# A change to a kernel

A Trainium2 kernel in raw Bass. Each change is traced through the code before it is run; then its result is given, and at the end why.

## The inputs

From the reference program:

~~~python
D_MODEL = 1024
BATCH = 1
SEQ = 512
DEPTH = 2
N_MIXERS = 2
N_A = (DEPTH + 1) // 2
N_B = DEPTH // 2
D_FF = 2816
LRU_WIDTH = D_MODEL
LRU_HEADS = 16
LRU_HEAD_DIM = LRU_WIDTH // LRU_HEADS
LRU_C = 8.0
CONV_WIDTH = 4
SG_WIDTH = D_MODEL
SG_HEADS = 8
SG_HEAD_DIM = SG_WIDTH // SG_HEADS
CHUNK = 128
NORM_EPS = 1e-6
DEPTH_2 = 1
N_MEM = 256
BRANCH_W = D_MODEL // 2
N_BRANCH = 3
MIX_W = N_BRANCH * BRANCH_W
FOX_HD = 64
FOX_HEADS = BRANCH_W // FOX_HD
FOX_W = FOX_HEADS * FOX_HD
Q_BLOCK = 128
FOX_FBIAS_OFFSET = 3.0
S5_W = BRANCH_W
S5_GROUP = 16
S5_GROUPS = S5_W // S5_GROUP
S5_STATE = 64
HG_DK = 128
HG_DV = 128
HG_HEADS = BRANCH_W // HG_DV
HG_W = HG_HEADS * HG_DV
HG_CHUNK = 64
X_HEADS = 4
X_HD = D_MODEL // X_HEADS
D_FF_2 = ((8 * D_MODEL + 3 * 256 - 1) // (3 * 256)) * 256
IN_SIZES = (FOX_W, FOX_W, FOX_W, FOX_HEADS, S5_W, HG_HEADS * HG_DK, HG_HEADS * HG_DK, HG_W, HG_W, N_BRANCH * D_MODEL)
IN_COLS = sum(IN_SIZES)
EPS = 1e-6
_drawn_inputs = setup_inputs
def setup_inputs(seed=0):
    out = dict(first_inputs(seed))
    for name, value in second_inputs(seed + 1).items():
        if name != "x":
            out[name + "_2"] = value
    return out
def setup_inputs(seed=0):
    import zlib
    import numpy as np
    out = dict(_drawn_inputs(seed))
    spreads = {}
    factors = {'rec_gate_a_b': 8.0,
     'rec_gate_x_b': 8.0,
     'sg_v_norm': 3.046,
     'norm_mix_2': 4.662,
     'fox_qnorm_2': 8.0,
     'fox_knorm_2': 8.0,
     's5_a_re_2': 64.0,
     's5_a_im_2': 39.04,
     's5_b_re_2': 53.048,
     's5_b_im_2': 54.656,
     's5_c_re_2': 52.592,
     's5_c_im_2': 55.256,
     's5_log_dt_2': 43.128,
     's5_b_glu_2': 64.0,
     'hg_onorm_2': 8.0,
     'norm_x_2': 8.0,
     'norm_mem_2': 8.0,
     'x_qnorm_2': 8.0,
     'x_knorm_2': 8.0,
     'norm_ffn_2': 15.226}
    for name, (base, spread) in spreads.items():
        noise = np.random.default_rng([zlib.crc32(name.encode()), seed]).standard_normal(out[name].shape)
        drawn = base * np.exp(spread * noise) if base else spread * noise
        out[name] = jnp.asarray(drawn.astype(out[name].dtype))
    for name, factor in factors.items():
        out[name] = (out[name] * factor).astype(out[name].dtype)
    return out
~~~

## The kernel

This version passes the check below. Parts that the changes do not touch are left out, as marked.

~~~python
from contextlib import ExitStack
import numpy as np
import concourse.bass as bass
from concourse import mybir
P = 128
T = 512
D = 1024
KD = D // P
FF = 2816
KF = FF // P
NMEM = 256
EPS = 1e-6
RING = 4
UNIT = 8 * P
AHEAD = 3
# ... lines 16 to 39 left out
        self.name, self.src, self.widths, self.bodies = name, src, widths, bodies
        self.per = len(widths)
        self.n = self.per * bodies
        self.results, self.base, self.rbase = results, base, rbase
# ... lines 44 to 46 left out
        self.sem, self.n = sem, 0
# ... lines 48 to 51 left out
def each_body(eng, n, body):
    if n == 1:
        body(0)
    else:
        with eng.Fori(0, n) as b:
            body(b)
LAST = {"ffn0": "down0", "rec": "rec_out", "ffn1": "down1", "ffn2": "down2", "sgu": "sg_out", "ffn3": "down3", "first": "down3", "yfox": "s5_in", "ys5": "merge01", "yhg": "merge01", "mix": "w_out", "xattn": "xo"}
def build(nc, io, stop=None):
    ctx = ExitStack()
    layers = {}
    order = []
    def layer(name, dram, widths, bodies, results, cols=None):
        base = order[-1].base + order[-1].n if order else 0
        rbase = order[-1].rbase + order[-1].results if order else 0
        def src(b, i):
# ... lines 67 to 69 left out
            rows = len(widths) // (KF * P // UNIT + 1)
            return io[dram][bass.ds((b * rows + row) * P, P), c0:c1]
        order.append(Layer(name, src, widths, bodies, results, base, rbase))
        layers[name] = order[-1]
# ... lines 74 to 106 left out
    base = -(-nc.sbuf_base // 64) * 64
    cursor = [base]
    def place(name, shape, dt=F32, at=None):
        size = int(np.prod(shape[1:])) * mybir.dt.size(dt)
        off = cursor[0] if at is None else at
        t = nc.alloc_sbuf_tensor_at(name, list(shape), dt, offset=off)
        if at is None:
            cursor[0] += -(-size // 32) * 32
        return t
    x = place("x_res", [P, KD, T])
    xg_hi = place("xg_hi", [P, KD, T], F32R)
    xg_lo = place("xg_lo", [P, KD, T], F32R)
# ... lines 119 to 123 left out
    sq = place("sq", [P, 2, T])
    ss = place("ss", [P, T])
    rstd = place("rstd", [P, T])
    par = place("par", [P, NPAR])
    ones = place("ones", [P, P])
    eps = place("eps", [P, 1])
# ... lines 130 to 133 left out
    ident = place("ident", [P, P])
    aux = cursor[0]
# ... lines 136 to 139 left out
    KB = 1024
# ... lines 141 to 159 left out
    bank = [ctx.enter_context(nc.psum_tensor(f"bank{i}", [P, T], F32)) for i in range(8)]
    R = work + 48 * KB
# ... lines 162 to 196 left out
    hq = place("hq", [P, 12, T], at=R)
# ... lines 198 to 204 left out
    memx = place("memx", [P, KD, NMEM], at=R)
    mem_hi = place("mem_hi", [P, KD, NMEM], F32R, at=R + 8 * KB)
    mem_lo = place("mem_lo", [P, KD, NMEM], F32R, at=R + 16 * KB)
    kx = place("kx", [P, KD, NMEM], at=R + 24 * KB)
    vx = place("vx", [P, 2, D], at=R + 32 * KB)
    msq = place("msq", [P, KD, NMEM], at=R + 24 * KB)
    qx = place("qx", [P, KD, T], at=work)
# ... lines 212 to 224 stand in the diff
    w_loaded = [sem(f"w_loaded{r}") for r in range(RING)]
    w_hi_ready, w_lo_ready = sem("w_hi_ready"), sem("w_lo_ready")
    unit_used = sem("unit_used")
    taken = sem("taken")
    x_in, par_in, ones_set = sem("x_in"), sem("par_in"), sem("ones_set")
    xg_hi_ready, xg_lo_ready = sem("xg_hi_ready"), sem("xg_lo_ready")
# ... lines 231 to 249 left out
        sem(n) for n in ("qk_sq", "qk_ss", "qk_std", "qk_rstd", "qk_spread", "qk_scaled"))
    ff_mm, ff_z, ff_ln, negc_step, negc_ready = (sem(n) for n in ("ff_mm", "ff_z", "ff_ln", "negc_step", "negc_ready"))
    att_s, att_nmax, att_exp, att_p, att_t, att_tc, att_o = (
        sem(n) for n in ("att_s", "att_nmax", "att_exp", "att_p", "att_t", "att_tc", "att_o"))
    fox_hi, fox_lo = sem("fox_hi"), sem("fox_lo")
    s5_act, s5_dve, s5_zero, s5_bprod, s5_bbar, s5_cx_ready, s5_bx_ready, s5_bt_mm, s5_bt_ready, iota_in = (
        sem(n) for n in ("s5_act", "s5_dve", "s5_zero", "s5_bprod", "s5_bbar", "s5_cx_ready", "s5_bx_ready", "s5_bt_mm", "s5_bt_ready", "iota_in"))
    s5_turn, s5_rot, s5_drive, s5_step, s5_prod, s5_nprod, s5_ymm, s5_y = (
        sem(n) for n in ("s5_turn", "s5_rot", "s5_drive", "s5_step", "s5_prod", "s5_nprod", "s5_ymm", "s5_y"))
    z_ready, z_hi_ready, z_lo_ready, glu_z, glu_sig, glu_out, s5_hi, s5_lo = (
        sem(n) for n in ("z_ready", "z_hi_ready", "z_lo_ready", "glu_z", "glu_sig", "glu_out", "s5_hi", "s5_lo"))
    levels_in, levels_ready, hg_zero, hg_key, hg_silu, hg_ln, hg_cum = (
        sem(n) for n in ("levels_in", "levels_ready", "hg_zero", "hg_key", "hg_silu", "hg_ln", "hg_cum"))
    hg_diff, hg_exp, hg_fac, hg_score, hg_sel, hg_dec = (
        sem(n) for n in ("hg_diff", "hg_exp", "hg_fac", "hg_score", "hg_sel", "hg_dec"))
    hg_kt, hg_ktc, hg_update, hg_state, hg_o, hg_osq, hg_oss, hg_std, hg_y, hg_hi, hg_lo = (
        sem(n) for n in ("hg_kt", "hg_ktc", "hg_update", "hg_state", "hg_o", "hg_osq", "hg_oss", "hg_std", "hg_y", "hg_hi", "hg_lo"))
    gate_tanh, merge_step, m_hi_ready, m_lo_ready = (
# ... lines 268 to 275 stand in the diff
    block = ctx.enter_context(nc.Block())
    def f32(ap):
        return ap.bitcast(F32)
    def tile(t, i):
        return t[:, bass.ds(i, 1), :].rearrange("p a t -> p (a t)")
    def col(name, i=0):
        return par[:, bass.ds(i + PARAMS[name], 1)]
# ... lines 283 to 294 left out
    def split_hi(act, L, b, i):
        if i >= L.per:
            b, i = b + 1, i - L.per
        if isinstance(b, int) and b == L.bodies:
            at = order.index(L) + 1
            if at == len(order):
                return
            L, b = order[at], 0
        r, w = i % RING, L.widths[i]
        act.wait_ge(w_loaded[r], b * (16 * L.per // RING) + 16 * (L.base // RING + i // RING + 1))
        if not (L.base == 0 and isinstance(b, int) and b == 0 and i < RING):
            act.wait_ge(unit_used, b * L.per + (L.base + i + 1 - RING))
        act.activation(w_hi[:, r, 0:w], w_stage[:, r, 0:w], ACT.Copy).then_inc(w_hi_ready, 1)
    def act_bodies(act, L, work=None, only=None):
        def body(b):
            for i in range(L.per):
                split_hi(act, L, b, i + AHEAD)
                if work is not None:
                    work(b, i)
        if only is not None:
            body(only)
            return
        if L.bodies > 1:
            each_body(act, L.bodies - 1, body)
        body(L.bodies - 1)
# ... lines 320 to 336 left out
    def project_unit(pe, L, b, i, hi, lo, ready=None, width=T):
        r = i % RING
        pe.wait_ge(w_lo_ready, b * L.per + (L.base + i + 1))
        pe.wait_ge(taken, b * L.per + max(L.rbase + i + 1 - RING, 0))
        for k in range(KD):
            if i == 0 and ready is not None:
                pe.wait_ge(ready[0], ready[1] + k + 1)
            mm = three_passes(pe, bank[r][:, 0:width], r, k, hi[:, k, :], lo[:, k, :], k == 0, k == KD - 1)
        mm.then_inc(unit_used, 1)
    def pe_project(pe, L, hi, lo, ready, after_first=None, width=T):
        def body(b):
            for i in range(L.per):
                project_unit(pe, L, b, i, hi, lo, ready, width)
        if after_first is None:
            each_body(pe, L.bodies, body)
        else:
            body(0)
            after_first()
            if L.bodies > 2:
                with pe.Fori(1, L.bodies) as b:
                    body(b)
            else:
                body(1)
    def pe_tokens_unit(pe, L, b, i, hi, lo, ntt=4):
# ... lines 361 to 373 left out
    def pe_project_tokens(pe, L, hi, lo, ntt=4):
        def body(b):
            for i in range(4):
                pe_tokens_unit(pe, L, b, i, hi, lo, ntt)
        if ntt == RING:
            each_body(pe, L.bodies, body)
        else:
            for b in range(L.bodies):
                body(b)
    def split_count(q):
        return KD * (q - (q > FINAL))
# ... lines 385 to 419 left out
    def pe_ffn(pe, i, q):
        U, L = layers[f"up{i}"], layers[f"down{i}"]
        pe_project(pe, U, xg_hi, xg_lo, (xg_lo_ready, split_count(q)), after_first=lambda: None)
# ... lines 423 to 435 left out
    def act_ffn(act, i):
        U = layers[f"up{i}"]
# ... lines 438 to 445 left out
    def dve_ffn(dve, i):
        U = layers[f"up{i}"]
# ... lines 448 to 517 left out
        act_chain(act, act.activation(u, u, ACT.Exp, scale=-1.0))
    def pe_rec(pe, q):
        R, Y, L = layers["rec_r"], layers["rec_y"], layers["rec_out"]
        pe_project(pe, R, xg_hi, xg_lo, (xg_lo_ready, split_count(q)), after_first=lambda: pe_norm_sum(pe, q) if False else None)
# ... lines 522 to 530 left out
        pe_project(pe, Y, xg_hi, xg_lo, None, after_first=gates)
        pe_project(pe, L, yh_hi, yh_lo, (yh_lo_ready, 0))
    def dve_rec(dve):
        R, Y = layers["rec_r"], layers["rec_y"]
# ... lines 535 to 576 left out
    def act_rec(act):
        R, Y = layers["rec_r"], layers["rec_y"]
        act_bodies(act, R)
        act_bodies(act, Y, only=0)
# ... lines 581 to 584 left out
        act_bodies(act, Y, only=1)
# ... lines 586 to 608 left out
        def split(m):
            act.wait_ge(yh_done, m + 1)
            act.activation(tile(yh_hi, m), tile(hs, m), ACT.Copy).then_inc(yh_hi_ready, 1)
# ... lines 612 to 617 left out
    def pe_sgu(pe, q):
        V, U, L = layers["sg_v"], layers["sg_u"], layers["sg_out"]
# ... lines 620 to 633 left out
    def dve_sgu(dve):
        V, U = layers["sg_v"], layers["sg_u"]
# ... lines 636 to 669 left out
    def act_sgu(act):
        V, U = layers["sg_v"], layers["sg_u"]
# ... lines 672 to 724 left out
    def pe_mix_a(pe):
        QK, V, S = layers["fox_qk"], layers["fox_v"], layers["s5_in"]
# ... lines 727 to 751 left out
    def dve_mix_a(dve):
        QK, V, S = layers["fox_qk"], layers["fox_v"], layers["s5_in"]
# ... lines 754 to 788 left out
    def act_mix_a(act):
        QK, V, S = layers["fox_qk"], layers["fox_v"], layers["s5_in"]
# ... lines 791 to 801 left out
        act_chain(act, act.activation(l, l, ACT.Exp, scale=-1.0))
        act.activation(l, l, ACT.Ln, bias=1.0).then_inc(ff_ln, 1)
# ... lines 804 to 826 left out
        act.activation(s5v(8), s5v(5), ACT.Sin, scale=0.5).then_inc(s5_act, 1)
# ... lines 828 to 870 left out
    FOX_STEPS = 32
# ... lines 872 to 874 left out
    def pe_fox(pe):
# ... lines 876 to 879 left out
        def scores(n):
            h, qi, keys = n // 4, n % 4, fox_keys(n)
            o, out = 64 * (h % 2), bank[4 + n % 2]
            if n >= 2:
                pe.wait_ge(att_exp, n - 1)
            pe.matmul(out[:, 0:keys], qk[o:o + 64, h // 2, qi * P:keys], qk[o:o + 64, 4 + h // 2, 0:keys],
                      start=True, stop=False)
            pe.matmul(out[:, 0:keys], sel8_r[:, h, :], negc_hi[:, 0:keys], start=False, stop=False)
            pe.matmul(out[:, 0:keys], sel8_r[:, h, :], negc_lo[:, 0:keys], start=False, stop=False)
            pe.matmul(out[:, qi * P:keys], ident_r[:], causal_r[:], start=False, stop=True).then_inc(att_s, 1)
        def transposes(n):
            pe.wait_ge(att_p, n + 1)
            if n >= 2:
                pe.wait_ge(att_tc, n - 1)
            for kb in range(n % 4 + 1):
                mm = pe.transpose(fox_tr[n % 2][:, kb * P:(kb + 1) * P], prob[:, n % 3, kb * P:(kb + 1) * P], ident[:])
            mm.then_inc(att_t, 1)
        def outputs(n):
            h, qi, pair = n // 4, n % 4, n // 8
            if n % 8 == 0 and pair >= 2:
                pe.wait_ge(fox_lo, pair - 1)
            pe.wait_ge(att_tc, n + 1)
            o = 64 * (h % 2)
            for kb in range(qi + 1):
                mm = pe.matmul(fox_o[pair % 2][o:o + 64, qi * P:(qi + 1) * P], vtok[:, kb, h * 64:(h + 1) * 64],
                               probT[:, n % 2, kb * P:(kb + 1) * P], start=kb == 0, stop=kb == qi)
            mm.then_inc(att_o, 1)
# ... lines 907 to 913 left out
    def dve_fox(dve):
        def row_max(n):
            dve.wait_ge(att_s, n + 1)
            dve_chain(dve, dve.reduce_max(att_m[:, n:n + 1], bank[4 + n % 2][:, 0:fox_keys(n)], AX.X, negate=True))
            dve.tensor_scalar(att_m[:, n:n + 1], att_m[:, n:n + 1], 0.125, None, ALU.mult).then_inc(att_nmax, 1)
        def scale(n):
            p = prob[:, n % 3, 0:fox_keys(n)]
            dve.wait_ge(att_exp, n + 1)
            dve_chain(dve, dve.reciprocal(att_l[:, n:n + 1], att_l[:, n:n + 1]))
            dve.tensor_scalar(p, p, att_l[:, n:n + 1], None, ALU.mult).then_inc(att_p, 1)
# ... lines 924 to 932 left out
    def act_fox(act):
        def exps(n):
            keys = fox_keys(n)
            act.wait_ge(att_nmax, n + 1)
            if n >= 3:
                act.wait_ge(att_t, n - 2)
            act.activation(prob[:, n % 3, 0:keys], bank[4 + n % 2][:, 0:keys], ACT.Exp, bias=att_m[:, n:n + 1],
                           scale=0.125, accum_out=att_l[:, n:n + 1]).then_inc(att_exp, 1)
        def copies(n):
            keys = fox_keys(n)
            act.wait_ge(att_t, n + 1)
            if n >= 2:
                act.wait_ge(att_o, n - 1)
            act.activation(probT[:, n % 2, 0:keys], fox_tr[n % 2][:, 0:keys], ACT.Copy).then_inc(att_tc, 1)
# ... lines 947 to 955 left out
    def pe_s5(pe):
        QFG, V = layers["hg_qfg"], layers["hg_v"]
        def outputs(t):
            j = 32 * (t % 4)
            out = bank[6 + (t // 4) % 2][j:j + 32, :]
            if t >= 8 and t % 4 == 0:
                pe.wait_ge(s5_y, t // 4 - 1)
            for n, (c, ready, count, product) in enumerate((
                    (0, s5_nprod, t + 1, ubuf[:]), (0, s5_prod, 3 * t + 1, gbuf[:]),
                    (1, s5_prod, 3 * t + 2, sq[:, 0, :]), (1, s5_prod, 3 * t + 3, sq[:, 1, :]))):
                pe.wait_ge(ready, count)
                mm = pe.matmul(out, s5_cx[:, c, t, :], product, start=n == 0, stop=n == 3)
            mm.then_inc(s5_ymm, 1)
# ... lines 969 to 993 left out
    def pool_s5(pool):
        QFG, V = layers["hg_qfg"], layers["hg_v"]
        def split(u):
            split_lo_unit(pool, *((QFG, u // 4, u % 4) if u < 12 else (V, 0, u - 12)))
        split(0)
        split(1)
        for t in range(16):
# ... lines 1001 to 1005 left out
            pool.tensor_tensor(sq[:, 0, :], gr, sin, ALU.mult).then_inc(s5_prod, 1)
            pool.wait_ge(s5_step, 6 * t + 6)
            pool.tensor_tensor(sq[:, 1, :], gi, cos, ALU.mult).then_inc(s5_prod, 1)
            if t + 2 < 16:
                split(t + 2)
    def dve_s5(dve):
        QFG, V = layers["hg_qfg"], layers["hg_v"]
        def turns(t):
# ... lines 1014 to 1016 left out
            dve_chain(dve, dve.tensor_scalar(turn[:], iota[:], tok, ROUND, ALU.mult, ALU.add))
            dve_chain(dve, dve.tensor_scalar(turn[:], turn[:], ROUND, None, ALU.subtract))
            dve.scalar_tensor_tensor(turn[:], iota[:], tok, turn[:], ALU.mult, ALU.subtract).then_inc(s5_turn, 1)
# ... lines 1020 to 1030 stand in the diff
            dve.wait_ge(s5_rot, 4 * t + 4)
            if t >= 2:
                dve.wait_ge(s5_prod, 3 * t - 3)
# ... lines 1034 to 1056 left out
        for t in range(4):
            dve.wait_ge(unit_used, V.base + 4)
# ... lines 1059 to 1063 left out
    def act_s5(act):
        QFG, V = layers["hg_qfg"], layers["hg_v"]
        act.dma_start(iota[:], io["c_iota"]).then_inc(iota_in, 16)
        act.dma_start(levels_f[:], io["c_levels"]).then_inc(levels_in, 16)
        act.preload_act_table(ACT.Sin)
        def rots(t):
# ... lines 1070 to 1074 left out
            act.activation(sin, turn[:], ACT.Sin, scale=TURN).then_inc(s5_rot, 1)
            act.activation(cos, turn[:], ACT.Sin, scale=TURN / 2).then_inc(s5_rot, 1)
            act.wait_ge(s5_rot, 4 * t + 2)
            act.activation(cos, cos, ACT.Square).then_inc(s5_rot, 1)
            act.wait_ge(s5_rot, 4 * t + 3)
            act.activation(cos, cos, ACT.Copy, scale=-2.0, bias=1.0).then_inc(s5_rot, 1)
        rots(0)
        def work(b, i):
# ... lines 1083 to 1095 stand in the diff
        act.wait_ge(levels_in, 16)
        act.activation(hm[:].rearrange("p l t -> p (l t)"), levels_f[:], ACT.Copy).then_inc(levels_ready, 1)
        for i in range(4):
# ... lines 1099 to 1101 left out
        for i in range(4):
            act.wait_ge(z_ready, i + 1)
            act.activation(y1_hi[:, i, :], su[:, i, :], ACT.Copy).then_inc(z_hi_ready, 1)
    def dve_z(dve):
        for i in range(4):
            dve.wait_ge(z_hi_ready, i + 1)
            dve.tensor_tensor(y1_lo[:, i, :], su[:, i, :], f32(y1_hi[:, i, :]), ALU.subtract).then_inc(z_lo_ready, 1)
# ... lines 1109 to 1117 left out
    def pe_merge_gate(pe, b, p, i):
        L, u, r, _ = triple(b, p)
        pe.wait_ge(w_lo_ready, L.base + u + i + 1)
        pe.wait_ge(taken, L.rbase + r + i + 1 - RING)
# ... lines 1122 to 1125 left out
        L, u, r, _ = triple(b, p)
# ... lines 1127 to 1134 left out
    gate_buf = (gbuf, ubuf)
    def dve_merge_gate(dve, b, p, i):
        L, u, r, _ = triple(b, p)
        if i == 0:
            dve.wait_ge(taken, L.rbase + r)
            if b:
                dve.wait_ge(merge_step, 2 * (4 * (b - 1) + p))
        dve.wait_ge(unit_used, L.base + u + i + 1)
        dve.tensor_tensor(gate_buf[i][:], bank[i][:], rstd[:], ALU.mult).then_inc(taken, 1)
    def dve_merge_branch(dve, b, p):
        L, u, r, n = triple(b, p)
# ... lines 1146 to 1154 left out
    def act_merge_split(act, b, p, i):
        L, u, r, _ = triple(b, p)
        split_hi(act, L, 0, u + i + AHEAD)
    def act_merge_gate(act, b, p, i):
        L, u, r, _ = triple(b, p)
# ... lines 1160 to 1175 left out
        L = layers["merge01"]
# ... lines 1177 to 1185 left out
    def dve_glu(dve):
        L = layers["merge01"]
        dve.wait_ge(taken, L.rbase + GLU_RESULT)
        for i in range(4):
            buf = gate_buf[i % 2][:]
            dve.wait_ge(unit_used, L.base + GLU_UNIT + i + 1)
# ... lines 1192 to 1196 left out
        for i in range(4):
            dve.wait_ge(s5_hi, i + 1)
            dve.tensor_tensor(y1_lo[:, i, :], su[:, i, :], f32(y1_hi[:, i, :]), ALU.subtract).then_inc(s5_lo, 1)
    def act_glu(act):
        L = layers["merge01"]
        for i in range(4):
            split_hi(act, L, 0, GLU_UNIT + i + AHEAD)
            act.wait_ge(taken, L.rbase + GLU_RESULT + i + 1)
            buf = gate_buf[i % 2][:]
            act.activation(buf, buf, ACT.Sigmoid, bias=col("s5_b_glu_2", i)).then_inc(glu_sig, 1)
        act.wait_ge(unit_used, L.base + GLU_UNIT + 4)
        for i in range(4):
            act.wait_ge(glu_out, i + 1)
            act.activation(y1_hi[:, i, :], su[:, i, :], ACT.Copy).then_inc(s5_hi, 1)
    m_hi = place("m_hi", [P, KD, T], F32R, at=work)
    m_lo = place("m_lo", [P, KD, T], F32R, at=work + 16 * KB)
    x_gain = {"k": "x_knorm_2", "q": "x_qnorm_2"}
    def act_load_mem(act):
# ... lines 1215 to 1224 stand in the diff
        act.wait_ge(mem_ss, 1)
        act.activation(rstd_m[:], bank[4][:, 0:NMEM], ACT.Sqrt, bias=eps[:], scale=1.0 / D).then_inc(mem_std, 1)
        act.wait_ge(mem_ss, 2)
        act.activation(rcol_m[:], bank[5][:, 0:2], ACT.Sqrt, bias=eps[:], scale=1.0 / D).then_inc(mem_std, 1)
    def dve_mem(dve):
        for k in range(KD):
            dve.wait_ge(mem_hi_ready, k + 1)
            dve.scalar_tensor_tensor(mem_lo[:, k, :], memx[:, k, :], col("norm_mem_2", k), f32(mem_hi[:, k, :]),
                                     ALU.mult, ALU.subtract).then_inc(mem_lo_ready, 1)
        dve.wait_ge(mem_std, 1)
        dve.reciprocal(rstd_m[:], rstd_m[:]).then_inc(mem_rstd, 1)
        dve.wait_ge(mem_std, 2)
        dve.reciprocal(rcol_m[:], rcol_m[:]).then_inc(mem_rstd, 1)
        dve.wait_ge(mem_rstd, 2)
    def pe_mem(pe):
# ... lines 1240 to 1243 left out
        for t in range(2):
            for k in range(KD):
                mm = pe.matmul(bank[5][:, t:t + 1], msq[:, k, t * P:(t + 1) * P], ones[:, 0:1], start=k == 0, stop=k == KD - 1)
        mm.then_inc(mem_ss, 1)
    def pe_e(pe):
        K, V, O = layers["xk"], layers["xv"], layers["w_out"]
        pe_merge_branch(pe, 2, 0)
        pe_triple(pe, 2, 1)
        pe_mem(pe)
# ... lines 1253 to 1261 stand in the diff
        dve_triple(dve, 2, 1)
        dve_mem(dve)
        dve_triple(dve, 2, 2)
        dve_triple(dve, 2, 3)
        def k_tiles(b):
            for mm in range(4):
                m = b * 4 + mm
                dve.wait_ge(unit_used, b * 4 + (K.base + mm + 1))
# ... lines 1270 to 1272 left out
        for m in range(KD):
            dve.wait_ge(m_hi_ready, m + 1)
            dve.scalar_tensor_tensor(m_lo[:, m, :], merged[:, m, :], 0.5, f32(m_hi[:, m, :]), ALU.mult, ALU.subtract).then_inc(m_lo_ready, 1)
        def v_tiles(b):
            for t in range(2):
                dve.wait_ge(unit_used, b * 4 + (V.base + 4))
# ... lines 1279 to 1285 stand in the diff
        act_triple(act, 2, 1)
        act_mem(act)
        act_triple(act, 2, 2)
        act_triple(act, 2, 3)
        for m in range(KD):
            act.wait_ge(merge_step, KD + m + 1)
            if m == 0:
# ... lines 1293 to 1426 stand in the diff
    hsc, kdT = sq[:, 0, :], sq[:, 1, :]
    def chunks(ap):
        return ap.rearrange("p (n t) -> p n t", t=P)
    def hg_q(h):
        return hq[:, h, :]
    def hg_b(h):
        return hq[:, 4 + h, :]
# ... lines 1434 to 1450 stand in the diff
        for n in range(4):
            c = slice(n * P, (n + 1) * P)
            dve.tensor_tensor_scan(hg_b(h)[:, c], ones[:], ss[:, c], 0.0, ALU.mult, ALU.add).then_inc(hg_cum, 1)
# ... lines 1454 to 1462 left out
    def dve_hg_difference(dve, h, l):
        e, b = hg_e(h, l), hg_b(h)
        if h == 0 and l == 0:
            dve.wait_ge(hg_cum, 4 * HEADS)
# ... lines 1467 to 1586 left out
    def act_hg_square(act, h):
        act.wait_ge(hg_o, h + 1)
        if h:
            act.wait_ge(hg_y, h)
        act.activation(ss[:], bank[4][:], ACT.Square).then_inc(hg_osq, 1)
    def pe_hg_sum(pe, h):
        pe.wait_ge(hg_osq, h + 1)
        pe.matmul(bank[5][:], ones[:], ss[:], start=True, stop=True).then_inc(hg_oss, 1)
    def act_hg_std(act, h):
        act.wait_ge(hg_oss, h + 1)
        act.activation(ss[:], bank[5][:], ACT.Sqrt, bias=eps[:], scale=1.0 / P).then_inc(hg_std, 1)
# ... lines 1598 to 1602 left out
    def act_hg_split(act, h):
        act.wait_ge(hg_y, h + 1)
        if h == 0:
            L, u, _, _ = triple(0, 1)
            act.wait_ge(unit_used, L.base + u + 3)
        act.activation(y0_hi[:, h, :], hg_g(h), ACT.Copy).then_inc(hg_hi, 1)
# ... lines 1609 to 1614 left out
        at = sum(SHARE[:h])
# ... lines 1616 to 1630 left out
    def pe_hg(pe):
# ... lines 1632 to 1634 left out
        for h in range(HEADS):
# ... lines 1636 to 1651 left out
            pe_hg_keys(pe, h)
            pe_share(pe, share(h, 4))
# ... lines 1654 to 1661 stand in the diff
        dve_glu(dve)
        dve_hg_difference(dve, 0, 0)
        dve_hg_difference(dve, 0, 1)
        for h in range(HEADS):
# ... lines 1666 to 1694 left out
            if h + 1 < HEADS:
                dve_hg_difference(dve, h + 1, 0)
                dve_hg_difference(dve, h + 1, 1)
            dve_share(dve, share(h, 4))
            dve_hg_state(dve, h)
# ... lines 1700 to 1708 stand in the diff
        act_glu(act)
        act.preload_act_table(ACT.Exp)
        act_hg_exp(act, 0, 0)
        act_hg_exp(act, 0, 1)
        for h in range(HEADS):
# ... lines 1714 to 1733 left out
            if h + 1 < HEADS:
                act_hg_exp(act, h + 1, 0)
                act_hg_exp(act, h + 1, 1)
            act_share_split(act, share(h, 4))
# ... lines 1738 to 1750 stand in the diff
    @block.sync
    def _(sp):
        sp.dma_start(par[:], io["params"]).then_inc(par_in, 16)
        for k in range(KD):
            sp.dma_start(x[:, k, :], io["xT"][k * P:(k + 1) * P, :]).then_inc(x_in, 16)
        sp.dma_start(ident[:], io["c_ident"]).then_inc(ident_in, 16)
        sp_rec(sp)
        for L in order:
# ... lines 1759 to 1762 left out
        if dbg:
            sp.wait_ge(dbg[0], 4)
            for j in range(8):
                sp.dma_start(io["outT"][j * P:(j + 1) * P, :], f32(dbg[1 + j // 4][:, j % 4, :])).then_inc(out_stored, 16)
            sp.wait_ge(out_stored, 16 * KD)
            return
        L = order[-1]
        sp.wait_ge(taken, L.rbase + L.results)
        for k in range(KD):
            sp.dma_start(io["outT"][k * P:(k + 1) * P, :], x[:, k, :]).then_inc(out_stored, 16)
        sp.wait_ge(out_stored, 16 * KD)
    @block.gpsimd
    def _(pool):
        pool.memset(ones[:], 1.0).then_inc(ones_set, 1)
        pool.memset(eps[:], EPS).then_inc(ones_set, 1)
        pool.memset(gate_w[:], 0.0).then_inc(gate_w_zero, 1)
        for L in order:
# ... lines 1780 to 1924 left out
def columns(w, order=None):
    k, m = w.shape
    u = w.reshape(k // P, P, m // P, P).transpose(2, 1, 0, 3)
    if order is not None:
        u = u[order]
    return np.ascontiguousarray(u).reshape(m, k)
# ... lines 1931 to 1936 left out
def layout(a):
# ... lines 1938 to 1967 left out
    part = {}
    at = 0
    for name, n in (("fq", 512), ("fk", 512), ("fv", 512), ("ff", 8), ("su", 512), ("hq", 512), ("hf", 512), ("hi", 512),
                    ("hg", 512), ("gl", 3 * D)):
        part[name] = w[:, at:at + n]
        at += n
    out["fox_qk"] = columns(np.concatenate([part["fq"], part["fk"]], axis=1))
    out["fox_v"], out["hg_v"] = token_blocks(part["fv"]), token_blocks(part["hi"])
# ... lines 1976 to 1982 stand in the diff
        gate = columns(part["gl"][:, b * D:(b + 1) * D]).reshape(4, 2, P, UNIT)
        branch = columns(wb[b * 512:(b + 1) * 512]).reshape(4, 2, P, 512).transpose(0, 2, 1, 3).reshape(4, 1, P, UNIT)
        merge.append(np.concatenate([gate, branch], axis=1))
    glu = np.zeros((4, P, UNIT), np.float32)
    glu[:, :, :UNIT // 2] = columns(a["s5_w_glu_2"][0]).reshape(4, P, UNIT // 2)
    out["merge01"] = np.concatenate([t.reshape(-1, UNIT) for t in (merge[0][2:], glu, merge[0][:2], merge[1])])
    out["merge2"] = merge[2].reshape(-1, UNIT)
    for c in ("re", "im"):
        out[f"s5_b_{c}"] = np.ascontiguousarray(a[f"s5_b_{c}_2"][0].reshape(16, 2, 64, 16).transpose(1, 2, 0, 3)).reshape(P, 256)
        out[f"s5_c_{c}"] = np.ascontiguousarray(a[f"s5_c_{c}_2"][0].reshape(16, 2, 16, 64).transpose(1, 3, 0, 2)).reshape(P, 256)
    for name in ("xk", "xq", "xo", "w_out"):
        out[name] = columns(a[name + "_2"][0])
    out["xv"] = token_blocks(a["xv_2"][0])
# ... lines 1996 to 2007 stand in the diff
    out["c_tri"] = (i[:, None] <= i[None, :]).astype(np.float32)
    out["c_causal"] = np.where(i[None, :] <= i[:, None], 0.0, -1e30).astype(np.float32)
    levels = [(i[:, None] // (2 * w) == i[None, :] // (2 * w)) & (i[:, None] % (2 * w) < w) & (i[None, :] % (2 * w) >= w)
              for w in (64, 32, 16, 8, 4, 2, 1)]
    out["c_levels"] = np.stack(levels + [i[:, None] == i[None, :]], axis=1).astype(np.float32).reshape(P, 8 * P)
    return out
def kernel(**inputs):
# ... lines 2015 to 2018 left out
    io = {k: nc.dram_tensor(k, list(v.shape), mybir.dt.from_np(v.dtype), kind="ExternalInput").ap()
          for k, v in arrays.items()}
    io["outT"] = nc.dram_tensor("outT", [D, T], F32, kind="ExternalOutput").ap()
# ... lines 2022 to 2024 left out
~~~

## The check

Each version is built for the chip and then run in the instruction-level simulator with its race detector on. The run must end, and the outputs must be finite and agree with the reference within bounds. A version can fail by a data race, a semaphore race, a deadlock, NaN or inf, wrong values, a read of memory that it has not written, or a refusal by the build. The simulator fills memory that was never written with NaN and refuses most reads of bytes that still belong to an earlier tile.

## Change 1, to the kernel above

~~~diff
--- before.py
+++ after.py
@@ -212,13 +212,10 @@
     o_hi = place("o_hi", [P, KD, T], F32R, at=work + 16 * KB)
     o_lo = place("o_lo", [P, KD, T], F32R, at=work + 32 * KB)
     rstd_m = place("rstd_m", [P, NMEM], at=aux)
-    x_sel = place("x_sel", [4, 4, P], at=aux + 1 * KB)
-    x_r = place("x_r", [4, T], at=aux + 3 * KB)
     rcol_m = place("rcol_m", [P, 2], at=aux + 5 * KB)
-    pick = place("pick", [P, 8], at=aux + 5 * KB + 32)
     xa_m = place("xa_m", [P, 16], at=aux + 5 * KB + 64)
     xa_l = place("xa_l", [P, 16], at=aux + 5 * KB + 128)
-    xprob = place("xprob", [P, 2, NMEM], at=R)
+    xprob = place("xprob", [P, 3, NMEM], at=R)
     xprobT = place("xprobT", [P, 2, 2, T], at=R + 8 * KB)
     def sem(name):
         return ctx.enter_context(nc.semaphore(name))
@@ -268,8 +265,7 @@
         sem(n) for n in ("gate_tanh", "merge_step", "m_hi_ready", "m_lo_ready"))
     mem_in, mem_sq, mem_hi_ready, mem_lo_ready, mem_ss, mem_std, mem_rstd = (
         sem(n) for n in ("mem_in", "mem_sq", "mem_hi_ready", "mem_lo_ready", "mem_ss", "mem_std", "mem_rstd"))
-    xn_sq, xn_ss, xn_std, xn_rstd, xn_spread, xn_scaled = (
-        sem(n) for n in ("xn_sq", "xn_ss", "xn_std", "xn_rstd", "xn_spread", "xn_scaled"))
+    xn_sq, xn_ss, xn_std, xn_scaled = (sem(n) for n in ("xn_sq", "xn_ss", "xn_std", "xn_scaled"))
     xo_hi_ready, xo_lo_ready = sem("xo_hi_ready"), sem("xo_lo_ready")
     dve_chain, act_chain = Chain(sem("dve_chain")), Chain(sem("act_chain"))
     out_stored = sem("out_stored")
@@ -1020,11 +1016,11 @@
         dve.wait_ge(iota_in, 16)
         turns(0)
         for t in range(16):
-            if 9 <= t < 13:
-                dve_hg_forget(dve, t - 9)
+            if t in (6, 8, 10, 12):
+                dve_hg_forget(dve, (t - 6) // 2)
             if t < 12:
                 dve.wait_ge(unit_used, QFG.base + t + 1)
-                dve.tensor_tensor(hq[:, t, :], bank[t % 4][:], rstd[:], ALU.mult).then_inc(taken, 1)
+                dve.tensor_tensor(hq[:, QFG_TILE[t], :], bank[t % 4][:], rstd[:], ALU.mult).then_inc(taken, 1)
             sin, cos, gr, gi = s5_state(t)
             dr, di, m0, m1 = bank[4][:], bank[5][:], s5_m[:, 0, :], s5_m[:, 1, :]
             n0 = 6 * t
@@ -1083,13 +1079,14 @@
             u = 4 * b + i
             if u < 15:
                 rots(u + 1)
-            if 8 <= u < 12:
-                act_hg_forget(act, u - 8)
+            if u in (4, 6, 8, 10):
+                act_hg_forget(act, (u - 4) // 2)
+            elif u in (5, 7, 9, 11):
+                act_hg_silu(act, (u - 5) // 2)
+            elif u >= 12:
+                act_hg_silu(act, 8 + u - 12)
+            if 4 <= u < 14:
                 act.preload_act_table(ACT.Sin)
-            if 12 <= u:
-                act_hg_silu(act, u - 12)
-                if u < 14:
-                    act.preload_act_table(ACT.Sin)
         for b in range(3):
             act_bodies(act, QFG, work, only=b)
         act_bodies(act, V, lambda b, i: work(3, i), only=0)
@@ -1215,10 +1212,8 @@
         act.wait_ge(hg_lo, 4)
         for k in range(KD):
             act.dma_start(memx[:, k, :], io["memT"][k * P:(k + 1) * P, :]).then_inc(mem_in, 16)
-        act.dma_start(x_sel[:].rearrange("p h t -> p (h t)"), io["c_selx"]).then_inc(mem_in, 16)
-        act.dma_start(pick[:], io["c_pick"]).then_inc(mem_in, 16)
     def act_mem(act):
-        act.wait_ge(mem_in, 16 * (KD + 2))
+        act.wait_ge(mem_in, 16 * KD)
         for k in range(KD):
             act.activation(msq[:, k, :], memx[:, k, :], ACT.Square).then_inc(mem_sq, 1)
             act.activation(mem_hi[:, k, :], memx[:, k, :], ACT.Copy, scale=col("norm_mem_2", k)).then_inc(mem_hi_ready, 1)
@@ -1253,9 +1248,10 @@
         pe_triple(pe, 2, 2)
         pe_triple(pe, 2, 3)
         pe_project(pe, K, mem_hi, mem_lo, (mem_lo_ready, 0), width=NMEM)
-        pe_project_tokens(pe, V, mem_hi, mem_lo, 2)
-        pe_head_squares(pe, "k")
-        pe_project(pe, O, m_hi, m_lo, (m_lo_ready, 0), after_first=lambda: pe_head_spread(pe, "k"))
+        for u in range(V.n):
+            pe_tokens_unit(pe, V, u // 4, u % 4, mem_hi, mem_lo, 2)
+            pe_head_square(pe, "k", u)
+        pe_project(pe, O, m_hi, m_lo, (m_lo_ready, 0))
     def dve_e(dve):
         K, V, O = layers["xk"], layers["xv"], layers["w_out"]
         dve_merge_branch(dve, 2, 0)
@@ -1279,7 +1275,8 @@
                 dve.tensor_scalar(vx[:, t, b * T:(b + 1) * T], bank[2 * b + t][:], rcol_m[:, t:t + 1], None, ALU.mult).then_inc(taken, 1)
         for b in range(V.bodies):
             v_tiles(b)
-        dve_head_rstd(dve, "k")
+            for h in (2 * b, 2 * b + 1):
+                dve_head_scale(dve, "k", h)
     def act_e(act):
         K, V = layers["xk"], layers["xv"]
         act_load_mem(act)
@@ -1293,134 +1290,170 @@
                 act.wait_ge(unit_used, layers["merge2"].base + 12)
             act.activation(m_hi[:, m, :], merged[:, m, :], ACT.Copy, scale=0.5).then_inc(m_hi_ready, 1)
         act_bodies(act, K)
-        act_bodies(act, V)
-        act_head_squares(act, "k")
-    def head_norm(which):
-        return (kx, NMEM, 0) if which == "k" else (qx, T, 1)
-    def act_head_squares(act, which):
-        t, n, later = head_norm(which)
+        def squares(b, i):
+            u = 4 * b + i
+            act_head_square(act, "k", u)
+            if u and u % 2 == 0:
+                act_head_std(act, "k", u // 2 - 1)
+        for b in range(V.bodies):
+            act_bodies(act, V, squares, only=b)
+        act_head_std(act, "k", 3)
+    def head_norm(which, h):
+        t, n, before = (kx, NMEM, h) if which == "k" else (qx, T, X_HEADS + h)
+        return t, n, before, bank[6 + h % 2 if which == "k" else 7][:, 0:n], gate_buf[h % 2][:, 0:n]
+    def act_head_square(act, which, i):
+        t, n, before, total, rms = head_norm(which, i // 2)
         L = layers["xk" if which == "k" else "xq"]
-        for i in range(KD):
-            act.wait_ge(taken, L.rbase + i + 1)
-            if i >= 2:
-                act.wait_ge(xn_ss, KD * later + i - 1)
-            act.activation(sq[:, i % 2, 0:n], t[:, i, :], ACT.Square).then_inc(xn_sq, 1)
-        act.wait_ge(xn_ss, KD * later + KD)
-        act.activation(x_r[:, 0:n], bank[6][0:4, 0:n], ACT.Sqrt, bias=eps[0:4, :], scale=1.0 / (2 * P)).then_inc(xn_std, 1)
-    def pe_head_squares(pe, which):
-        t, n, later = head_norm(which)
-        for i in range(KD):
-            pe.wait_ge(xn_sq, KD * later + i + 1)
-            pe.matmul(bank[6][0:4, 0:n], pick[:, 4 - i // 2:8 - i // 2], sq[:, i % 2, 0:n],
-                      start=i == 0, stop=i == KD - 1).then_inc(xn_ss, 1)
-    def pe_head_spread(pe, which):
-        t, n, later = head_norm(which)
-        pe.wait_ge(xn_rstd, later + 1)
-        for h in range(4):
-            s = 4 * later + h
-            if s >= 2:
-                pe.wait_ge(xn_scaled, 2 * (s - 1))
-            pe.matmul(bank[6 + h % 2][:, 0:n], x_sel[:, h, :], x_r[:, 0:n], start=True, stop=True).then_inc(xn_spread, 1)
-    def dve_head_rstd(dve, which):
-        t, n, later = head_norm(which)
-        dve.wait_ge(xn_std, later + 1)
-        dve.reciprocal(x_r[:, 0:n], x_r[:, 0:n]).then_inc(xn_rstd, 1)
-        for h in range(4):
-            dve.wait_ge(xn_spread, 4 * later + h + 1)
-            for i in range(2):
-                m = 2 * h + i
-                dve.scalar_tensor_tensor(t[:, m, :], t[:, m, :], col(x_gain[which], i), bank[6 + h % 2][:, 0:n],
-                                         ALU.mult, ALU.mult).then_inc(xn_scaled, 1)
+        s = 2 * before + i % 2
+        act.wait_ge(taken, L.rbase + i + 1)
+        if s >= 2:
+            act.wait_ge(xn_ss, s - 1)
+        act.activation(sq[:, i % 2, 0:n], t[:, i, :], ACT.Square).then_inc(xn_sq, 1)
+    def pe_head_square(pe, which, i):
+        t, n, before, total, rms = head_norm(which, i // 2)
+        s = 2 * before + i % 2
+        if i % 2 == 0 and before >= 1:
+            pe.wait_ge(xn_std, before if which == "q" else max(before - 1, 0))
+        pe.wait_ge(xn_sq, s + 1)
+        pe.matmul(total, ones[:], sq[:, i % 2, 0:n], start=i % 2 == 0, stop=i % 2 == 1).then_inc(xn_ss, 1)
+    def act_head_std(act, which, h):
+        t, n, before, total, rms = head_norm(which, h)
+        act.wait_ge(xn_ss, 2 * before + 2)
+        if before >= 2:
+            act.wait_ge(xn_scaled, 2 * (before - 1))
+        act.activation(rms, total, ACT.Sqrt, bias=eps[:], scale=1.0 / (2 * P)).then_inc(xn_std, 1)
+    def dve_head_scale(dve, which, h):
+        t, n, before, total, rms = head_norm(which, h)
+        dve.wait_ge(xn_std, before + 1)
+        dve_chain(dve, dve.reciprocal(rms, rms))
+        for i in range(2):
+            m = 2 * h + i
+            dve.scalar_tensor_tensor(t[:, m, :], t[:, m, :], col(x_gain[which], i), rms, ALU.mult, ALU.mult).then_inc(xn_scaled, 1)
+    X_HEADS = 4
+    X_STEPS = 4 * X_HEADS
+    X_SLOTS = X_STEPS + 6
+    def cross_unit(n):
+        return 4 + n // 2 if n % 2 == 0 and n < 8 else None
+    def cross_norm(n):
+        return n // 4 + 1 if n % 4 == 1 and n < 12 else None
+    def cross_out(n):
+        return (n - 5) // 4 if n >= 5 and (n - 5) % 4 == 0 else None
     def pe_cross(pe):
         Q, O = layers["xq"], layers["xo"]
-        pe_project(pe, Q, xg_hi, xg_lo, (xg_lo_ready, split_count(8)))
-        pe_head_squares(pe, "q")
-        pe_head_spread(pe, "q")
         def scores(n):
             h, qi = n // 4, n % 4
             if n >= 2:
                 pe.wait_ge(att_exp, FOX_STEPS + n - 1)
-            if qi == 0:
-                pe.wait_ge(xn_scaled, KD + 2 * h + 2)
+            pe.wait_ge(xn_scaled, 2 * (X_HEADS + h + 1))
             for i in range(2):
                 mm = pe.matmul(bank[4 + n % 2][:, 0:NMEM], qx[:, 2 * h + i, qi * P:(qi + 1) * P], kx[:, 2 * h + i, :],
                                start=i == 0, stop=i == 1)
             mm.then_inc(att_s, 1)
-        scores(0)
-        for n in range(16):
-            h, qi = n // 4, n % 4
-            if n < 15:
-                scores(n + 1)
+        def transposes(n):
             pe.wait_ge(att_p, FOX_STEPS + n + 1)
-            if n >= 1:
-                pe.wait_ge(att_tc, FOX_STEPS + n)
-            else:
-                pe.wait_ge(xn_scaled, 2 * KD)
+            pe.wait_ge(att_tc, FOX_STEPS + n)
             for kb in range(2):
-                mm = pe.transpose(bank[6][:, kb * P:(kb + 1) * P], xprob[:, n % 2, kb * P:(kb + 1) * P], ident[:])
+                mm = pe.transpose(bank[6][:, kb * P:(kb + 1) * P], xprob[:, n % 3, kb * P:(kb + 1) * P], ident[:])
             mm.then_inc(att_t, 1)
-            if qi == 3:
-                pe.wait_ge(att_tc, FOX_STEPS + n + 1)
-                for i in range(2):
-                    m = 2 * h + i
-                    if m >= 2:
-                        pe.wait_ge(xo_lo_ready, m - 1)
-                    for kb in range(2):
-                        mm = pe.matmul(bank[(7, 3)[i]][:], vx[:, kb, m * P:(m + 1) * P], xprobT[:, h % 2, kb, :],
-                                       start=kb == 0, stop=kb == 1)
-                    mm.then_inc(att_o, 1)
+        def outputs(h):
+            pe.wait_ge(att_tc, FOX_STEPS + 4 * h + 4)
+            for i in range(2):
+                m = 2 * h + i
+                if h < 2:
+                    pe.wait_ge(taken, Q.rbase + 4 + m + 1)
+                else:
+                    pe.wait_ge(xo_lo_ready, m - 3)
+                for kb in range(2):
+                    mm = pe.matmul(bank[m % 4][:], vx[:, kb, m * P:(m + 1) * P], xprobT[:, h % 2, kb, :],
+                                   start=kb == 0, stop=kb == 1)
+                mm.then_inc(att_o, 1)
+        for u in range(4):
+            project_unit(pe, Q, 0, u, xg_hi, xg_lo, (xg_lo_ready, split_count(8)))
+        pe_head_square(pe, "q", 0)
+        pe_head_square(pe, "q", 1)
+        for n in range(X_SLOTS):
+            if cross_unit(n) is not None:
+                project_unit(pe, Q, cross_unit(n) // 4, cross_unit(n) % 4, xg_hi, xg_lo)
+            if n < X_STEPS:
+                scores(n)
+            if cross_norm(n) is not None:
+                pe_head_square(pe, "q", 2 * cross_norm(n))
+                pe_head_square(pe, "q", 2 * cross_norm(n) + 1)
+            if 0 <= n - 2 < X_STEPS:
+                transposes(n - 2)
+            if cross_out(n - 1) is not None:
+                outputs(cross_out(n - 1))
         pe_project(pe, O, o_hi, o_lo, (xo_lo_ready, 0))
     def dve_cross(dve):
         Q = layers["xq"]
-        def q_tiles(b):
-            for mm in range(4):
-                dve.wait_ge(unit_used, b * 4 + (Q.base + mm + 1))
-                dve.tensor_tensor(tile(qx, b * 4 + mm), bank[mm][:], rstd[:], ALU.mult).then_inc(taken, 1)
-        each_body(dve, Q.bodies, q_tiles)
-        dve_head_rstd(dve, "q")
+        def q_tile(u):
+            dve.wait_ge(unit_used, Q.base + u + 1)
+            dve.tensor_tensor(qx[:, u, :], bank[u % 4][:], rstd[:], ALU.mult).then_inc(taken, 1)
         def row_max(n):
             dve.wait_ge(att_s, FOX_STEPS + n + 1)
             dve_chain(dve, dve.reduce_max(xa_m[:, n:n + 1], bank[4 + n % 2][:, 0:NMEM], AX.X, negate=True))
             dve.tensor_scalar(xa_m[:, n:n + 1], xa_m[:, n:n + 1], 1.0 / 16, None, ALU.mult).then_inc(att_nmax, 1)
-        row_max(0)
-        for n in range(16):
-            h, qi = n // 4, n % 4
-            if n < 15:
-                row_max(n + 1)
+        def scale(n):
             dve.wait_ge(att_exp, FOX_STEPS + n + 1)
             dve_chain(dve, dve.reciprocal(xa_l[:, n:n + 1], xa_l[:, n:n + 1]))
-            dve.tensor_scalar(xprob[:, n % 2, :], xprob[:, n % 2, :], xa_l[:, n:n + 1], None, ALU.mult).then_inc(att_p, 1)
-            if qi == 3:
+            dve.tensor_scalar(xprob[:, n % 3, :], xprob[:, n % 3, :], xa_l[:, n:n + 1], None, ALU.mult).then_inc(att_p, 1)
+        for u in range(4):
+            q_tile(u)
+        dve_head_scale(dve, "q", 0)
+        for n in range(X_SLOTS + 1):
+            if n < X_STEPS:
+                row_max(n)
+            if cross_unit(n) is not None:
+                q_tile(cross_unit(n))
+            if 0 <= n - 1 < X_STEPS:
+                scale(n - 1)
+            if cross_norm(n - 1) is not None:
+                dve_head_scale(dve, "q", cross_norm(n - 1))
+            if cross_out(n - 2) is not None:
                 for i in range(2):
-                    m = 2 * h + i
+                    m = 2 * cross_out(n - 2) + i
                     dve.wait_ge(xo_hi_ready, m + 1)
-                    dve.tensor_tensor(o_lo[:, m, :], bank[(7, 3)[i]][:], f32(o_hi[:, m, :]), ALU.subtract).then_inc(xo_lo_ready, 1)
+                    dve.tensor_tensor(o_lo[:, m, :], bank[m % 4][:], f32(o_hi[:, m, :]), ALU.subtract).then_inc(xo_lo_ready, 1)
     def act_cross(act):
         Q = layers["xq"]
-        act_bodies(act, Q)
-        act_head_squares(act, "q")
         def exps(n):
             act.wait_ge(att_nmax, FOX_STEPS + n + 1)
-            if n >= 2:
-                act.wait_ge(att_t, FOX_STEPS + n - 1)
-            act.activation(xprob[:, n % 2, :], bank[4 + n % 2][:, 0:NMEM], ACT.Exp, bias=xa_m[:, n:n + 1],
+            if n >= 3:
+                act.wait_ge(att_t, FOX_STEPS + n - 2)
+            act.activation(xprob[:, n % 3, :], bank[4 + n % 2][:, 0:NMEM], ACT.Exp, bias=xa_m[:, n:n + 1],
                            scale=1.0 / 16, accum_out=xa_l[:, n:n + 1]).then_inc(att_exp, 1)
-        exps(0)
-        for n in range(16):
+        def copies(n):
             h, qi = n // 4, n % 4
-            if n < 15:
-                exps(n + 1)
             act.wait_ge(att_t, FOX_STEPS + n + 1)
             if h >= 2:
                 act.wait_ge(att_o, FOX_STEPS + 2 * (h - 1))
             act.activation(xprobT[:, h % 2, :, qi * P:(qi + 1) * P], bank[6][:, 0:2 * P].rearrange("p (k t) -> p k t", t=P),
                            ACT.Copy).then_inc(att_tc, 1)
-            if qi == 3:
+        def split(u):
+            split_hi(act, Q, u // 4, u % 4 + AHEAD)
+        for u in range(4):
+            split(u)
+            if u in (1, 2):
+                act_head_square(act, "q", u - 1)
+        act_head_std(act, "q", 0)
+        for n in range(X_SLOTS + 1):
+            if cross_unit(n) is not None:
+                split(cross_unit(n))
+            if n < X_STEPS:
+                exps(n)
+            if cross_norm(n) is not None:
+                act_head_square(act, "q", 2 * cross_norm(n))
+                act_head_square(act, "q", 2 * cross_norm(n) + 1)
+                act_head_std(act, "q", cross_norm(n))
+            if 0 <= n - 2 < X_STEPS:
+                copies(n - 2)
+            if cross_out(n - 2) is not None:
                 for i in range(2):
-                    m = 2 * h + i
+                    m = 2 * cross_out(n - 2) + i
                     act.wait_ge(att_o, FOX_STEPS + m + 1)
-                    act.activation(o_hi[:, m, :], bank[(7, 3)[i]][:], ACT.Copy).then_inc(xo_hi_ready, 1)
+                    act.activation(o_hi[:, m, :], bank[m % 4][:], ACT.Copy).then_inc(xo_hi_ready, 1)
     HEADS = 4
+    QFG_TILE = (4, 5, 6, 7, 0, 1, 2, 3, 8, 9, 10, 11)
     LEVELS = [64, 32, 16, 8, 4, 2, 1]
     STEPS = len(LEVELS) + 2
     KD_STEP, QE_STEP = len(LEVELS), len(LEVELS) + 1
@@ -1434,17 +1467,16 @@
     def hg_g(h):
         return hq[:, 8 + h, :]
     def act_hg_forget(act, h):
-        act.wait_ge(taken, layers["hg_qfg"].rbase + 4 + h + 1)
+        act.wait_ge(taken, layers["hg_qfg"].rbase + h + 1)
         act.activation(hk[:, h, :], hg_b(h), ACT.Sigmoid, scale=-1.0).then_inc(hg_key, 1)
         if h:
             act.wait_ge(hg_cum, 4 * h)
         act_chain(act, act.activation(ss[:], hg_b(h), ACT.Abs))
         act_chain(act, act.activation(ss[:], ss[:], ACT.Exp, scale=-1.0))
         act.activation(ss[:], ss[:], ACT.Ln, bias=1.0).then_inc(hg_ln, 1)
-    def act_hg_silu(act, h):
-        for i in (h, 8 + h):
-            act.wait_ge(taken, layers["hg_qfg"].rbase + i + 1)
-            act.activation(hq[:, i, :], hq[:, i, :], ACT.Silu).then_inc(hg_silu, 1)
+    def act_hg_silu(act, i):
+        act.wait_ge(taken, layers["hg_qfg"].rbase + QFG_TILE.index(i) + 1)
+        act.activation(hq[:, i, :], hq[:, i, :], ACT.Silu).then_inc(hg_silu, 1)
     def dve_hg_forget(dve, h):
         dve.wait_ge(hg_ln, h + 1)
         dve_chain(dve, dve.scalar_tensor_tensor(ss[:], hg_b(h), 0.0, ss[:], ALU.min, ALU.subtract))
@@ -1654,8 +1686,8 @@
             pe_hg_update(pe, h)
         pe_merge_gate(pe, 2, 0, 0)
         pe_hg_out(pe, HEADS - 1)
+        pe_hg_sum(pe, HEADS - 1)
         pe_merge_gate(pe, 2, 0, 1)
-        pe_hg_sum(pe, HEADS - 1)
     def dve_hg(dve):
         dve_triple(dve, 0, 2)
         dve_triple(dve, 0, 3)
@@ -1700,9 +1732,9 @@
         dve_merge_gate(dve, 2, 0, 0)
         for i in range(HEADS - 1):
             dve_hg_split(dve, i)
-        dve_merge_gate(dve, 2, 0, 1)
         dve_hg_y(dve, HEADS - 1)
         dve_hg_split(dve, HEADS - 1)
+        dve_merge_gate(dve, 2, 0, 1)
     def act_hg(act):
         act_triple(act, 0, 2)
         act_triple(act, 0, 3)
@@ -1738,13 +1770,12 @@
             act_share_gate(act, share(h, 4))
         act_merge_split(act, 2, 0, 0)
         act_merge_gate(act, 2, 0, 0)
-        for i in range(HEADS - 1):
+        act_hg_square(act, HEADS - 1)
+        act_hg_std(act, HEADS - 1)
+        act_merge_split(act, 2, 0, 1)
+        for i in range(HEADS):
             act_hg_split(act, i)
-        act_hg_square(act, HEADS - 1)
-        act_merge_split(act, 2, 0, 1)
         act_merge_gate(act, 2, 0, 1)
-        act_hg_std(act, HEADS - 1)
-        act_hg_split(act, HEADS - 1)
         act_merge_split(act, 2, 0, 2)
     def has(name):
         return name in [L.name for L in order]
@@ -1976,7 +2007,7 @@
     out["ff_w"] = np.ascontiguousarray(part["ff"].reshape(KD, P, 8).transpose(1, 0, 2)).reshape(P, KD * 8)
     out["ff_b"] = a["fox_fbias_2"].reshape(8, 1)
     out["s5_in"] = columns(part["su"])
-    out["hg_qfg"] = columns(np.concatenate([part["hq"], part["hf"], part["hg"]], axis=1))
+    out["hg_qfg"] = columns(np.concatenate([part["hf"], part["hq"], part["hg"]], axis=1))
     wb = a["w_branch_2"][0]
     merge = []
     for b in range(3):
@@ -1996,12 +2027,10 @@
     out["memT"] = np.ascontiguousarray(a["mem_2"][0].T)
     def rows(n, width, value):
         return np.repeat(np.eye(n, dtype=np.float32) * np.float32(value), width, axis=1)
-    out["c_sel8"], out["c_selx"] = rows(8, P, 8.0), rows(4, P, 1.0)
+    out["c_sel8"] = rows(8, P, 8.0)
     out["c_spread"] = rows(16, 64, 1.0)
     out["c_pack"] = np.zeros((P, 32), np.float32)
     out["c_pack"][np.arange(P), 16 + np.arange(P) // 64] = 1.0
-    out["c_pick"] = np.zeros((P, 8), np.float32)
-    out["c_pick"][:, 4] = 1.0
     out["c_iota"] = np.tile(np.arange(T, dtype=np.float32), (P, 1))
     i = np.arange(P)
     out["c_ident"] = np.eye(P, dtype=np.float32)
~~~

### Trace

1. Hunks in order.
 - Buffers: `x_sel`, `x_r` and `pick` go; `xprob` becomes [P,3,NMEM] at R.
 - Semaphores: `xn_rstd` and `xn_spread` go.
 - S5: DVE runs `dve_hg_forget` at t = 6, 8, 10, 12 and writes `hq` tile `QFG_TILE[t]`. ACT runs forget at u = 4, 6, 8, 10 and silu at u = 5, 7, 9, 11 and 12..15.
 - Memory load: two DMAs fewer, so the wait is 16*KD.
 - `pe_e`/`dve_e`/`act_e`: key squares run between V units, in banks 6 and 7, with rms in `gate_buf`.
 - Cross attention: software pipeline over 22 slots, outputs in bank m % 4, head sums in bank 7.
 - hg: `act_hg_forget` and `act_hg_silu` wait counts; tail order on PE, DVE and ACT.
 - Host: hf before hq; `c_selx` and `c_pick` go.

2. Buffers. `xprob` is 3*256*4 = 3 KiB at R, and `xprobT` starts at R+8 KiB. `kx` at R+24 KiB and `vx` at R+32 KiB stay clear. The old `memx` underneath is last read in `act_mem`/`dve_mem`, long before. No printed line still uses the removed names.

3. Weight order. hf now fills units 0..3, and `QFG_TILE` sends t = 0..3 to tiles 4..7, which are `hg_b(0..3)`. Units 4..7 (hq) go to tiles 0..3, and hg stays at 8..11. Data and names agree. `act_hg_forget(h)` waits `rbase + h + 1`, the take of tile 4+h. Silu of tile 0 waits index 4 + 1 = 5, and tile 8 waits 9. Both are right.

4. Can the S5 loop lock? DVE t = 6 waits `hg_ln` 1 from ACT u = 4, which needs `rots(5)` and `taken` rbase+1, both behind DVE t = 6. ACT u = 6 waits `hg_cum` 4, supplied by DVE t = 6. DVE t = 12 waits `hg_ln` 4 from ACT u = 10, which waits `hg_cum` 12 from DVE t = 10. ACT u = 11 silu of tile 3 waits take 8. No cycle if turns run one step ahead; the line issuing them is left out. The Sin reload covers u = 4..13, and `rots(15)` at u = 14 precedes that silu.

5. Earlier use of `ss`, `hk` and the `hq` tiles: is another reader still live? Their overlays and the consumers of `hg_silu` are left out. The silu total stays 8, and ACT issues all its silus before any `hg_exp`. No printed line contradicts the move.

6. Memory load. Eight DMAs of 16 make 128, which equals `16 * KD`. This is the full count, so all data has landed.

7. Key norms. For k, s = i. ACT square i waits `xn_ss` i-1, so the matmul of the same `sq` slot is done. PE waits `xn_std` 1 before head 2 (bank 6) and 2 before head 3 (bank 7). V results sit in banks 0..3 by `bank[2 * b + t]`, so banks 6 and 7 are apart.
 ACT u = 2 runs std 0 (`xn_ss` 2), u = 4 std 1, u = 6 std 2. Std 2 waits `xn_scaled` 2, from DVE after `v_tiles(0)`, which needs V unit 3. PE reaches unit 3 with squares 0..2, which ACT gives at u ≤ 2. Std 3 waits `xn_scaled` 4. No cycle.

8. Is bank 6 or `gate_buf` still in use by the merge? ACT's first square waits `taken` of xk's first tile. DVE issues that take after all merge work, and the VectorE queue is strict FIFO by the Trainium skill. PE's first sum waits `xn_sq` 1, hence comes later. The all-ones matmul writes the sum on all 128 partitions, so rms is written everywhere it is read. `dve_chain` stands between the reciprocal and its use, needed because the Trainium skill says same-engine read-after-write is not safe without a wait.

9. Removal of the spread. `pe_project(pe, O, ...)` without `after_first` goes through `each_body`, as K does. The scaled `kx` is guarded by `xn_scaled >= 2 * (X_HEADS + h + 1)`, at least 10, which includes all 8 key increments.

10. Cross start. ACT split(0) makes unit 3, and split(1..3) make 4..6. Squares 0 and 1 wait takes rbase+1 and +2, and for q s = 8 + i. PE squares wait `xn_std` 4, then `xn_sq` 9 and 10. Std q0 waits `xn_ss` 10 and `xn_scaled` 6 (key head 2, the same buffer). DVE scale waits `xn_std` 5. Scores(0) waits 10. This closes.

11. Slots 0..6.
 - n = 0: PE unit 4 waits take rbase+1; ACT splits unit 7, needing `unit_used` base+4.
 - n = 1: PE scores(1), then squares 2 and 3; ACT exps(1), the two squares, std q1 (`xn_ss` 12, `xn_scaled` 8). DVE's row_max(1) comes before anything that needs std q1.
 - n = 2: unit 5 was split at u = 2; transposes(0) needs `att_p` 33 and `att_tc` 32. DVE then scales head 1.
 - n = 4: scores(4) waits `xn_scaled` 12, met at DVE n = 2.
 - n = 5: std q2, `xn_ss` 14.
 - n = 6: outputs(0) waits `att_tc` 36 from copies(3) at ACT n = 5. Banks 0 and 1 wait takes rbase+5 and +6, exactly units 4 and 5.

12. Slot reuse. exps(3) waits `att_t` 33, transposes(0), so `xprob` slot 0 is free. copies(8) waits `att_o` 34, outputs(0). Bank 6: transposes(n) waits `att_tc` 32+n. Bank 7: each new head sum waits the previous std. Banks 4 and 5: scores(n) waits exps(n-2), which follows the maximum through `att_nmax`.

13. Last trips. ACT emits `o_hi` for heads 0..3 at n = 7, 11, 15, 19, and DVE follows in the same slots. outputs(2) at PE n = 14 waits `xo_lo_ready` 1 and 2; outputs(3) at n = 18 waits 3 and 4. Loops to 22 and 23 reach all of them.

14. Does xo unit 0 overwrite bank 0 while m = 4 is being read? Of the outputs' counts its first matmul waits only `xo_lo_ready` 1, and PE has otherwise seen 4. But DVE does `o_lo` of m = 4 at n = 15 and scale(15) at n = 16. transposes(15) waits `att_p` 48 from that scale, so the DVE read is ahead of it in a strict FIFO. ACT's read at n = 15 precedes copies(15), and outputs(3) waits `att_tc` 48. Both readers are ordered. Later units follow the k = 7 wait for `xo_lo_ready` 8, which covers banks 1..3.

15. hg tail. ACT's square(3) needs `hg_o` 4 and `hg_y` 3; PE sum follows, then std(3). DVE blocks in `dve_hg_split(0)` until ACT, after std(3) and the merge2 unit 4 split (merge2 unit 0 used), runs split 0. Neither step waits on the blocked DVE instruction, given that `hg_y(2)` sits in the unseen loop. ACT split(3) waits `hg_y` 4, which DVE issues after splits 0..2. The second gate follows on all three engines. `act_load_mem` still waits `hg_lo` 4.

16. Weighing. No printed count is wrong and no cycle appears. The riskiest new access is xo's first write to bank 0, which `pe.wait_ge(att_p, FOX_STEPS + n + 1)` and the wait in `outputs(3)` close. What remains is the unseen overlays and the unseen consumers of `hg_silu`. The forecast is that the version should pass.

Verdict before the run: it passes the check (chance of passing: 80 in 100).

### Result

The version passed the check.

## Why change 1 passed

A near version failed with a data race:

~~~text
PsumBankConflict: PSUM bank conflict (core 0): Activation READ(bank0) and the earlier PE WRITE(bank0) both use PSUM bank 0, partitions 0-31, and nothing orders them: the earlier instruction is PE instruction #10651 and engine Activation is only synchronized with PE instructions through #10635.
Prior Instruction I-16509 :  PE Matmult out=[dt.float32@bank0_set:[[512, 128], [1, 512]]] in=[dt.float32r@o_lo_140_set+2048:[[4096, 128], [1, 512]], dt.float32r@w_hi_53_set+512:[[4096, 128], [1, 128]]] start_tensor_calc=False stop_tensor_calc=False tile_size=(128, 128) tile_position=(0, 0) 
[cut]
~~~

From that version to this one:

~~~diff
--- before.py
+++ after.py
@@ -1360,10 +1360,10 @@
             for i in range(2):
                 m = 2 * h + i
-                if h == 0:
-                    pe.wait_ge(taken, Q.rbase + 5 + i)
+                if h < 2:
+                    pe.wait_ge(taken, Q.rbase + 4 + m + 1)
                 else:
-                    pe.wait_ge(xo_lo_ready, m - 1)
+                    pe.wait_ge(xo_lo_ready, m - 3)
                 for kb in range(2):
-                    mm = pe.matmul(bank[i][:], vx[:, kb, m * P:(m + 1) * P], xprobT[:, h % 2, kb, :],
+                    mm = pe.matmul(bank[m % 4][:], vx[:, kb, m * P:(m + 1) * P], xprobT[:, h % 2, kb, :],
                                    start=kb == 0, stop=kb == 1)
                 mm.then_inc(att_o, 1)
@@ -1414,5 +1414,5 @@
                     m = 2 * cross_out(n - 2) + i
                     dve.wait_ge(xo_hi_ready, m + 1)
-                    dve.tensor_tensor(o_lo[:, m, :], bank[i][:], f32(o_hi[:, m, :]), ALU.subtract).then_inc(xo_lo_ready, 1)
+                    dve.tensor_tensor(o_lo[:, m, :], bank[m % 4][:], f32(o_hi[:, m, :]), ALU.subtract).then_inc(xo_lo_ready, 1)
     def act_cross(act):
         Q = layers["xq"]
@@ -1452,5 +1452,5 @@
                     m = 2 * cross_out(n - 2) + i
                     act.wait_ge(att_o, FOX_STEPS + m + 1)
-                    act.activation(o_hi[:, m, :], bank[i][:], ACT.Copy).then_inc(xo_hi_ready, 1)
+                    act.activation(o_hi[:, m, :], bank[m % 4][:], ACT.Copy).then_inc(xo_hi_ready, 1)
     HEADS = 4
     QFG_TILE = (4, 5, 6, 7, 0, 1, 2, 3, 8, 9, 10, 11)
~~~

The weakest place is the handover from attention outputs to the `xo` projection. `xo` unit 0 writes bank 0, and of the outputs' counts its first matmul needs only `xo_lo_ready` 1, already met.

In the near version output m used `bank[i]`, so m = 6 sat in bank 0. `outputs(3)` waited only for `xo_lo_ready` 5 and 6. PE then went straight into `xo` unit 0, whose wait for 7 comes only at k = 6. The message's PE write reads `o_lo` at +2048 and `w_hi` at +512, which is k = 1 if the offsets are bytes and k = 4 if they are elements; either comes before k = 6. The Activation read of bank 0 is likely the `o_hi` copy of m = 6; the message does not name it.

With `bank[m % 4]`, m = 6 and 7 lie in banks 2 and 3, reached by `xo` units 2 and 3 after unit 0 has waited for 8. Bank 0's last output is m = 4. Its ACT read precedes `copies(15)`, required through `att_tc` 48; its DVE read precedes `scale(15)`, required through `att_p` 48.

The rule, from the Trainium skill and the message: two engines on one bank and quadrant need an order, and a wait on an older output's count gives none for a newer one.

The trace in hindsight. The forecast was right. Step 14 decided it: it asks exactly the near version's question, bank 0 at the start of `xo`, and closes it with `att_p` 48 for the DVE read and `att_tc` 48 for the ACT read. Recounted: `scale(15)` at DVE n = 16 follows the m = 4 `o_lo` at n = 15; `copies(15)` at ACT n = 17 follows the `o_hi` at n = 15.



Steps 4, 5 and 15 rested partly on left-out lines: the issue of `turns`, the overlays and `hg_silu` consumers, and `hg_y(2)` in the head loop. The pass settles those doubts for the simulator; a chip run is not run.

To carry over. When one phase's results share PSUM banks with the next phase's accumulators, take each bank's last output and find the wait that puts both its ACT and DVE reads before the next phase's first matmul there. A per-k operand wait orders only the k it has reached.
